# Pairing the softmax normalisation of even and odd heads in the attention pipeline, and the engine of the HGRN2 query-by-gate product

A Trainium2 kernel in Tile, reviewed for correctness before it was run.

## The reference

~~~python
import jax, jax.numpy as jnp
from jax import lax
import numpy as np
D_MODEL = 1024
BATCH = 1
SEQ = 512
DEPTH = 1
HG_HEADS = 4
HG_HD = 128
HG_WIDTH = HG_HEADS * HG_HD
HG_CHUNK = 64
NSA_HEADS = 8
NSA_KV_HEADS = 2
NSA_HD = 64
NSA_GROUP = NSA_HEADS // NSA_KV_HEADS
NSA_WIDTH = NSA_HEADS * NSA_HD
NSA_KV_WIDTH = NSA_KV_HEADS * NSA_HD
N_BRANCH = 3
CMP_BLOCK = 32
CMP_STRIDE = 16
CMP_HIDDEN = 256
SLC_BLOCK = 64
SLC_TOPK = 16
SLC_Q_CHUNK = 64
WIN = 512
WIN_Q_BLOCK = 128
MIX_WIDTH = HG_WIDTH + NSA_WIDTH
ROPE_DIM = NSA_HD // 4
ROPE_THETA = 500000.0
D_FF = 2816
CONV_W = 3
EPS = 1e-6
NEG = -1e30
IN_SIZES = [HG_WIDTH] * 4 + [NSA_WIDTH] + [NSA_KV_WIDTH] * 6 + [N_BRANCH * NSA_HEADS]
IN_COLS = sum(IN_SIZES)
kernel_name = "hymba_hgrn2_nsa_convffn_adaln"
def rmsnorm(x, g):
    xf = x.astype(jnp.float32)
    y = xf * lax.rsqrt(jnp.mean(xf * xf, axis=-1, keepdims=True) + EPS)
    return (y * g.astype(jnp.float32)).astype(x.dtype)
def rope_partial(x, pos):
    half = ROPE_DIM // 2
    inv = ROPE_THETA ** (-jnp.arange(half, dtype=jnp.float32) * 2.0 / ROPE_DIM)
    ang = pos.astype(jnp.float32)[:, None, :, None] * inv
    cos, sin = jnp.cos(ang), jnp.sin(ang)
    xf = x.astype(jnp.float32)
    x1, x2, rest = xf[..., :half], xf[..., half:ROPE_DIM], xf[..., ROPE_DIM:]
    out = jnp.concatenate([x1 * cos - x2 * sin, x2 * cos + x1 * sin, rest], axis=-1)
    return out.astype(x.dtype)
def to_heads(z, n, hd):
    B, T, _ = z.shape
    return z.reshape(B, T, n, hd).transpose(0, 2, 1, 3)
def hgrn2(q_pre, f_pre, i_pre, g_pre, lb, norm_g):
    B, T, _ = q_pre.shape
    f32 = jnp.float32
    nc = T // HG_CHUNK
    zf = f_pre.astype(f32)
    lbf = lb.astype(f32)
    logf = jnp.logaddexp(jnp.log(lbf), jnp.log1p(-lbf) + jax.nn.log_sigmoid(zf))
    k = (1.0 - lbf) * jax.nn.sigmoid(-zf)
    q = jax.nn.silu(q_pre.astype(f32))
    v = i_pre.astype(f32)
    def chunked(z):
        return z.reshape(B, nc, HG_CHUNK, HG_HEADS, HG_HD).transpose(1, 0, 3, 2, 4)
    qc, kc, vc = chunked(q), chunked(k), chunked(v)
    bc = jnp.cumsum(chunked(logf), axis=-2)
    causal = jnp.tril(jnp.ones((HG_CHUNK, HG_CHUNK), dtype=bool))
    def step(S, inp):
        qi, ki, vi, bi = inp
        o_inter = jnp.einsum('bhtk,bhkv->bhtv', qi * jnp.exp(bi), S)
        diff = bi[:, :, :, None, :] - bi[:, :, None, :, :]
        dec = jnp.where(causal[:, :, None], jnp.exp(jnp.minimum(diff, 0.0)), 0.0)
        A = jnp.einsum('bhtsk,bhsk->bhts', dec * qi[:, :, :, None, :], ki)
        o = o_inter + jnp.einsum('bhts,bhsv->bhtv', A, vi)
        bl = bi[:, :, -1:, :]
        S = jnp.exp(bl[:, :, 0, :])[..., None] * S + jnp.einsum('bhsk,bhsv->bhkv', ki * jnp.exp(bl - bi), vi)
        return S, o
    S0 = jnp.zeros((B, HG_HEADS, HG_HD, HG_HD), f32)
    _, o = lax.scan(step, S0, (qc, kc, vc, bc))
    o = o.transpose(1, 0, 3, 2, 4).reshape(B, T, HG_HEADS, HG_HD)
    g = jax.nn.silu(g_pre.astype(f32)).reshape(B, T, HG_HEADS, HG_HD)
    o = rmsnorm(o, norm_g) * g
    return o.reshape(B, T, HG_WIDTH).astype(q_pre.dtype)
def compress(blocks, pe, w1, w2):
    B, G, n, L, hd = blocks.shape
    flat = (blocks + pe).reshape(B, G, n, L * hd)
    return jax.nn.silu(flat @ w1) @ w2
def nsa(q_pre, kc_pre, vc_pre, ks_pre, vs_pre, kw_pre, vw_pre, g_pre, pos, q_g, k_g, pe, w1, w2):
    B, T, _ = q_pre.shape
    f32 = jnp.float32
    G, R, hd = NSA_KV_HEADS, NSA_GROUP, NSA_HD
    scale = NSA_HD ** -0.5
    tpos = jnp.arange(T)
    q = rope_partial(rmsnorm(to_heads(q_pre, NSA_HEADS, hd), q_g), pos).reshape(B, G, R, T, hd)
    k_c = rope_partial(rmsnorm(to_heads(kc_pre, G, hd), k_g[0]), pos)
    k_s = rope_partial(rmsnorm(to_heads(ks_pre, G, hd), k_g[1]), pos)
    k_w = rope_partial(rmsnorm(to_heads(kw_pre, G, hd), k_g[2]), pos)
    v_c, v_s, v_w = to_heads(vc_pre, G, hd), to_heads(vs_pre, G, hd), to_heads(vw_pre, G, hd)
    n_cmp = (T - CMP_BLOCK) // CMP_STRIDE + 1
    cidx = np.arange(n_cmp)[:, None] * CMP_STRIDE + np.arange(CMP_BLOCK)[None]
    k_cmp = compress(k_c[:, :, cidx], pe[0], w1[0], w2[0])
    v_cmp = compress(v_c[:, :, cidx], pe[1], w1[1], w2[1])
    s = jnp.einsum('bgrtd,bgnd->bgrtn', q, k_cmp).astype(f32) * scale
    cvalid = jnp.asarray(cidx[:, -1])[None, :] <= tpos[:, None]
    any_valid = jnp.any(cvalid, axis=-1, keepdims=True)
    p_cmp = jax.nn.softmax(jnp.where(cvalid, s, NEG), axis=-1) * any_valid
    o_cmp = jnp.einsum('bgrtn,bgnd->bgrtd', p_cmp.astype(v_cmp.dtype), v_cmp)
    nb = T // SLC_BLOCK
    n_sel = min(SLC_TOPK, nb)
    cst = np.arange(n_cmp) * CMP_STRIDE
    sst = np.arange(nb) * SLC_BLOCK
    ovl = np.clip(np.minimum(cst[:, None] + CMP_BLOCK, sst[None] + SLC_BLOCK)
                  - np.maximum(cst[:, None], sst[None]), 0, None) / CMP_BLOCK
    M = jnp.asarray(ovl, dtype=f32)
    imp = jnp.einsum('bgtn,nj->bgtj', p_cmp.sum(axis=2), M)
    cur = tpos // SLC_BLOCK
    j = jnp.arange(nb)
    forced = (j[None] == 0) | (j[None] == cur[:, None]) | (j[None] == cur[:, None] - 1)
    blk_causal = j[None] <= cur[:, None]
    imp = jnp.where(blk_causal, jnp.where(forced, jnp.inf, imp), -1.0)
    _, sel = lax.top_k(imp, n_sel)
    kb = k_s.reshape(B, G, nb, SLC_BLOCK, hd)
    vb = v_s.reshape(B, G, nb, SLC_BLOCK, hd)
    nq = T // SLC_Q_CHUNK
    q_ch = q.reshape(B, G, R, nq, SLC_Q_CHUNK, hd).transpose(3, 0, 1, 2, 4, 5)
    sel_ch = sel.reshape(B, G, nq, SLC_Q_CHUNK, n_sel).transpose(2, 0, 1, 3, 4)
    t_ch = tpos.reshape(nq, SLC_Q_CHUNK)
    gather = jax.vmap(jax.vmap(lambda blocks, ix: blocks[ix]))
    offs = jnp.arange(SLC_BLOCK)
    def sel_chunk(args):
        qc, ic, tc = args
        kg = gather(kb, ic)
        vg = gather(vb, ic)
        sc = jnp.einsum('bgrqd,bgqnld->bgrqnl', qc, kg).astype(f32) * scale
        kpos = ic[..., None] * SLC_BLOCK + offs
        m = kpos <= tc[None, None, :, None, None]
        sc = jnp.where(m[:, :, None], sc, NEG)
        shp = sc.shape
        p = jax.nn.softmax(sc.reshape(shp[:-2] + (shp[-2] * shp[-1],)), axis=-1).reshape(shp)
        return jnp.einsum('bgrqnl,bgqnld->bgrqd', p.astype(vg.dtype), vg)
    o_slc = lax.map(sel_chunk, (q_ch, sel_ch, t_ch))
    o_slc = o_slc.transpose(1, 2, 3, 0, 4, 5).reshape(B, G, R, T, hd)
    nwb = T // WIN_Q_BLOCK
    span = WIN + WIN_Q_BLOCK
    widx = np.arange(nwb)[:, None] * WIN_Q_BLOCK + np.arange(span)[None]
    padw = ((0, 0), (0, 0), (WIN, 0), (0, 0))
    kwin = jnp.pad(k_w, padw)[:, :, widx]
    vwin = jnp.pad(v_w, padw)[:, :, widx]
    qw = q.reshape(B, G, R, nwb, WIN_Q_BLOCK, hd)
    sw = jnp.einsum('bgrnqd,bgnkd->bgrnqk', qw, kwin).astype(f32) * scale
    kpos = jnp.asarray(widx - WIN)[:, None, :]
    qpos = (jnp.arange(nwb)[:, None] * WIN_Q_BLOCK + jnp.arange(WIN_Q_BLOCK)[None])[:, :, None]
    mw = (kpos <= qpos) & (qpos - kpos < WIN) & (kpos >= 0)
    pw = jax.nn.softmax(jnp.where(mw, sw, NEG), axis=-1)
    o_win = jnp.einsum('bgrnqk,bgnkd->bgrnqd', pw.astype(vwin.dtype), vwin).reshape(B, G, R, T, hd)
    gates = jax.nn.sigmoid(g_pre.astype(f32)).reshape(B, T, NSA_HEADS, N_BRANCH)
    gates = gates.transpose(0, 2, 1, 3).reshape(B, G, R, T, N_BRANCH)
    o = (gates[..., 0:1] * o_cmp.astype(f32) + gates[..., 1:2] * o_slc.astype(f32)
         + gates[..., 2:3] * o_win.astype(f32))
    o = o.reshape(B, NSA_HEADS, T, hd).transpose(0, 2, 1, 3).reshape(B, T, NSA_WIDTH)
    return o.astype(q_pre.dtype)
def causal_dwconv(u, w, b):
    T = u.shape[1]
    up = jnp.pad(u, ((0, 0), (CONV_W - 1, 0), (0, 0)))
    y = b
    for j in range(CONV_W):
        y = y + up[:, j:j + T] * w[j]
    return y
def setup_inputs(seed: int = 0) -> dict:
    key = jax.random.key(seed)
    ks = jax.random.split(key, 24)
    f32 = jnp.float32
    def nrm(k, shape, s):
        return jax.random.normal(k, shape, f32) * s
    return {
        "x": nrm(ks[0], (BATCH, SEQ, D_MODEL), 1.0),
        "c": nrm(ks[1], (BATCH, D_MODEL), 1.0),
        "positions": (jnp.arange(SEQ, dtype=jnp.int32)[None]
                      + jax.random.randint(ks[2], (BATCH, 1), 0, 4096, dtype=jnp.int32)),
        "w_ada": nrm(ks[3], (DEPTH, D_MODEL, 6 * D_MODEL), D_MODEL ** -0.5),
        "b_ada": nrm(ks[4], (DEPTH, 6 * D_MODEL), 0.02),
        "norm1_g": 1.0 + nrm(ks[5], (DEPTH, D_MODEL), 0.02),
        "w_in": nrm(ks[6], (DEPTH, D_MODEL, IN_COLS), D_MODEL ** -0.5),
        "lb_logits": nrm(ks[7], (DEPTH + 1, HG_WIDTH), 1.0),
        "hg_norm_g": 1.0 + nrm(ks[8], (DEPTH, HG_HD), 0.02),
        "q_norm_g": 1.0 + nrm(ks[9], (DEPTH, NSA_HD), 0.02),
        "k_norm_g": 1.0 + nrm(ks[10], (DEPTH, N_BRANCH, NSA_HD), 0.02),
        "pe_cmp": nrm(ks[11], (DEPTH, 2, CMP_BLOCK, NSA_HD), 0.02),
        "w_cmp1": nrm(ks[12], (DEPTH, 2, CMP_BLOCK * NSA_HD, CMP_HIDDEN), (CMP_BLOCK * NSA_HD) ** -0.5),
        "w_cmp2": nrm(ks[13], (DEPTH, 2, CMP_HIDDEN, NSA_HD), CMP_HIDDEN ** -0.5),
        "w_out": nrm(ks[14], (DEPTH, MIX_WIDTH, D_MODEL), MIX_WIDTH ** -0.5),
        "norm2_g": 1.0 + nrm(ks[15], (DEPTH, D_MODEL), 0.02),
        "w_up": nrm(ks[16], (DEPTH, D_MODEL, 2 * D_FF), D_MODEL ** -0.5),
        "conv_w": nrm(ks[17], (DEPTH, CONV_W, 2 * D_FF), CONV_W ** -0.5),
        "conv_b": nrm(ks[18], (DEPTH, 2 * D_FF), 0.02),
        "w_down": nrm(ks[19], (DEPTH, D_FF, D_MODEL), D_FF ** -0.5),
    }
def reference(x, c, positions, w_ada, b_ada, norm1_g, w_in, lb_logits, hg_norm_g, q_norm_g,
              k_norm_g, pe_cmp, w_cmp1, w_cmp2, w_out, norm2_g, w_up, conv_w, conv_b, w_down):
    offsets = np.cumsum(IN_SIZES)[:-1].tolist()
    lbs = jnp.cumsum(jax.nn.softmax(lb_logits.astype(jnp.float32), axis=0), axis=0)
    cs = jax.nn.silu(c)
    for l in range(DEPTH):
        mod = cs @ w_ada[l] + b_ada[l]
        sh1, sc1, gt1, sh2, sc2, gt2 = [m[:, None, :] for m in jnp.split(mod, 6, axis=-1)]
        h = rmsnorm(x, norm1_g[l]) * (1.0 + sc1) + sh1
        z = h @ w_in[l]
        (hq, hf, hi, hgt, nq_, kc_, vc_, ks_, vs_, kw_, vw_, ng_) = jnp.split(z, offsets, axis=-1)
        o_hg = hgrn2(hq, hf, hi, hgt, lbs[l], hg_norm_g[l])
        o_nsa = nsa(nq_, kc_, vc_, ks_, vs_, kw_, vw_, ng_, positions, q_norm_g[l], k_norm_g[l],
                    pe_cmp[l], w_cmp1[l], w_cmp2[l])
        mix = jnp.concatenate([o_hg, o_nsa], axis=-1) @ w_out[l]
        x = x + gt1 * mix
        h2 = rmsnorm(x, norm2_g[l]) * (1.0 + sc2) + sh2
        u = causal_dwconv(h2 @ w_up[l], conv_w[l], conv_b[l])
        a, v = jnp.split(u, 2, axis=-1)
        x = x + gt2 * ((jax.nn.silu(a) * v) @ w_down[l])
    return x
_drawn_inputs = setup_inputs
def setup_inputs(seed=0):
    import zlib
    import numpy as np
    out = dict(_drawn_inputs(seed))
    spreads = {}
    factors = {'norm1_g': 6.484,
     'hg_norm_g': 8.0,
     'q_norm_g': 8.0,
     'k_norm_g': 8.0,
     'pe_cmp': 64.0,
     'norm2_g': 17.031,
     'conv_b': 19.956}
    for name, (base, spread) in spreads.items():
        noise = np.random.default_rng([zlib.crc32(name.encode()), seed]).standard_normal(out[name].shape)
        drawn = base * np.exp(spread * noise) if base else spread * noise
        out[name] = __import__('jax').numpy.asarray(drawn.astype(out[name].dtype))
    for name, factor in factors.items():
        out[name] = (out[name] * factor).astype(out[name].dtype)
    return out
~~~

## The kernel before

This version passed the check below.

Parts that the change does not touch are left out, as marked.

~~~python
from contextlib import ExitStack
import numpy as np
import concourse.bass as bass
import concourse.tile as tile
from concourse import mybir
from concourse._compat import with_exitstack
F32 = mybir.dt.float32
F32R = mybir.dt.float32r
BF16 = mybir.dt.bfloat16
I32 = mybir.dt.int32
U8 = mybir.dt.uint8
AF = mybir.ActivationFunctionType
ALU = mybir.AluOpType
AX = mybir.AxisListType
PSUM = bass.MemoryType.PSUM
P = 128
T = 512
NT = T // P
D = 1024
KT = D // P
FF = 2816
NFF = FF // P
EPS = 1e-6
NEG = -1e30
HD = 64
NCMP = 31
WARM = 8
WARM2 = 8
NPE = 3
AHD = 3
WARM3 = 8
WARM4 = 6
PGP = 0
FLU = 1
FO = 1
FP1 = 4
FP3 = 6
LAG = 4
AN = 70
DN = 28
L1N = 46
L0N = 19
ADN = 44
LEVELS = (1, 2, 4, 8, 16, 32, 64)
C_IDENT = 0
C_LMASK = 128
C_CMASK = C_LMASK + sum(P // n for n in LEVELS)
C_CAUS = C_CMASK + NT * 32
C_BLK = C_CAUS + P
C_INV = C_BLK + 4
C_ANY = C_INV + 8
C_COLS = C_ANY + NT
ROPE_INV = [1.0, 0.1939227432012558, 0.03760603070259094, 0.007292664609849453,
# ... lines 54 to 74 left out
def hybrid_layer_kernel(ctx: ExitStack, tc: tile.TileContext, d: dict, out: bass.AP, dbg=None):
    nc = tc.nc
    ve, sc, gp, pe, sp = nc.vector, nc.scalar, nc.gpsimd, nc.tensor, nc.sync
    cst = ctx.enter_context(tc.tile_pool(name="cst", bufs=1))
    gran = ctx.enter_context(tc.tile_pool(name="gran", bufs=32))
    wp = ctx.enter_context(tc.tile_pool(name="wp", bufs=2))
    tp = ctx.enter_context(tc.tile_pool(name="tp", bufs=2))
    sm = ctx.enter_context(tc.tile_pool(name="sm", bufs=4))
    psum = ctx.enter_context(tc.tile_pool(name="psum", bufs=8, space=PSUM))
# ... lines 84 to 88 left out
    def G(shape, dt=F32, s="g"):
        return gran.tile([P] + list(shape), dt, tag="g", name=nm(s))
    def PS(s="ps"):
        return psum.tile([P, 512], F32, tag="b", name=nm(s))
    def TMP(shape, dt=F32, tag="tmp"):
# ... lines 94 to 96 left out
        if n > 256:
            return tp.tile(shape, dt, tag="t2", name=nm(tag), bufs=8)
        return tp.tile(shape, dt, tag="t1", name=nm(tag), bufs=4)
    def SM(shape, tag, dt=F32):
        return sm.tile(shape, dt, tag=tag, name=nm(tag))
# ... lines 102 to 110 left out
    def dump(name, ap):
        if dbg is not None:
            o = nc.dram_tensor("dbg_" + name, ap.shape, F32, kind="ExternalOutput").ap()
# ... lines 114 to 166 left out
    def issue():
        if len(issued) < len(loads):
            name, shape, pieces = loads[len(issued)]
            raw = wp.tile([P] + shape, F32, tag="raw", name=nm("raw"))
# ... lines 171 to 181 left out
    def parts(raw, eng=None, g=False):
        if g:
            hi, lo = (G(list(raw.shape)[1:], F32R, s="wg") for _ in range(2))
        else:
            hi = wp.tile(list(raw.shape), F32R, tag="whi", name=nm("whi"))
            lo = wp.tile(list(raw.shape), F32R, tag="wlo", name=nm("wlo"))
# ... lines 188 to 213 left out
    crow = cst.tile([8, P], F32, name="crow")
    sp.dma_start(crow, d["c"].rearrange("b (k p) -> (b k) p", p=P))
    cb = cst.tile([P, C_COLS], F32, name="cb")
# ... lines 217 to 219 left out
    vrow = cst.tile([72, P], F32, name="vrow")
# ... lines 221 to 242 left out
    def load_qf():
        k = len(raw_q)
        if k % 4 == 0:
            t = wp.tile([P, 4, 512], F32, tag="raw", name=nm("raw"))
# ... lines 247 to 257 left out
    posi = cst.tile([P, NT], I32, name="posi")
    sp.dma_start(posi, d["positions"].rearrange("b (i p) -> p (b i)", p=P))
    gains = cst.tile([P, 4, HD], F32, name="gains")
    sp.dma_start(gains[:, 0], d["q_norm_g"][0].partition_broadcast(P))
    sp.dma_start(gains[:, 1:4], d["k_norm_g"][0].partition_broadcast(P))
    hgg = cst.tile([P, 1], F32, name="hgg")
    sp.dma_start(hgg, d["hg_norm_g"].rearrange("b e -> e b"))
    ones = cst.tile([P, P], F32, name="ones")
# ... lines 266 to 271 left out
    mhalf = cst.tile([P, 16], F32, name="mhalf")
# ... lines 273 to 275 left out
    csig = cst.tile([P, 8], F32, name="csig")
    sc.activation(csig, vps[:, 0:8], AF.Tanh, scale=0.5)
    cs = cst.tile([P, 8], F32, name="cs")
    ve.scalar_tensor_tensor(cs, csig, 1.0, vps[:, 0:8], ALU.add, ALU.mult)
    ve.tensor_scalar(cs, cs, 0.5, None, ALU.mult)
    cs32 = cst.tile([P, KT, 32], F32, name="cs32")
    ve.tensor_copy(cs32, cs.unsqueeze(2).to_broadcast([P, KT, 32]))
    sel = cst.tile([P, 1], F32, name="sel")
# ... lines 284 to 291 left out
    vt = cst.tile([P, 72], F32, name="vt")
    ve.tensor_copy(vt, vps[:, 8:80])
    bsc1 = cst.tile([P, 8], F32, name="bsc1")
    ve.tensor_scalar(bsc1, vt[:, 8:16], 1.0, None, ALU.add)
    ss1 = cst.tile([P, NT], F32, name="ss1")
    rs1 = cst.tile([P, NT], F32, name="rs1")
    def rstd(o, s, scale, eps):
        n = s.shape[-1]
        ve.tensor_scalar(o, s, scale, eps, ALU.mult, ALU.add)
        gp.tensor_tensor(o, o, mhalf[:, 0:n], ALU.pow)
    xnT = [G([2, T], s="xnT") for _ in range(4)]
    def xn_flip(i):
        for half in range(2):
# ... lines 305 to 308 left out
            for e in range(2):
                src = ps[:, e * 256:e * 256 + 256].rearrange("p (k t) -> p k t", k=2)
                (sc.copy if e else ve.tensor_copy)(xnT[2 * half + e][:, :, i * P:(i + 1) * P], src)
    a1 = cst.tile([P, 8], F32, name="a1")
    sh1 = cst.tile([P, 8], F32, name="sh1")
# ... lines 314 to 329 left out
    def h_tile(k, adc):
# ... lines 331 to 334 left out
        xk = xnT[k // 2][:, k % 2]
        sc.activation(xk, xk, AF.Identity, bias=sh1[:, k:k + 1], scale=a1[:, k:k + 1])
        sc.copy(h[:, 0], xk)
        ve.tensor_tensor(h[:, 1], xk, f32(h[:, 0]), ALU.subtract)
        hT.append(h)
    identr = cst.tile([P, P], F32R, name="identr")
    onesr = cst.tile([P, P], F32R, name="onesr")
    identb = cst.tile([P, P], BF16, name="identb")
    causb = cst.tile([P, P], BF16, name="causb")
    bsc2 = cst.tile([P, 8], F32, name="bsc2")
    lbv = cst.tile([P, 4], F32, name="lbv")
    fc1 = cst.tile([P, 4], F32, name="fc1")
    fc2 = cst.tile([P, 4], F32, name="fc2")
    fc2n = cst.tile([P, 4], F32, name="fc2n")
    def gate_tables():
        gp.tensor_copy(identb, ident)
        gp.tensor_copy(causb, cb[:, C_CAUS:C_CAUS + P])
        sc.copy(identr, ident)
        sc.copy(onesr, ones)
        ve.tensor_scalar(bsc2, vt[:, 32:40], 1.0, None, ALU.add)
        ve.tensor_tensor(lbv, vt[:, 64:68], vt[:, 68:72], ALU.subtract)
        sc.activation(lbv, lbv, AF.Tanh, scale=0.5)
        ve.tensor_scalar(fc1, lbv, 0.25, 0.75, ALU.mult, ALU.add)
        ve.tensor_scalar(fc2, lbv, -0.25, 0.25, ALU.mult, ALU.add)
        ve.tensor_scalar(fc2n, fc2, -1.0, None, ALU.mult)
    sn = cst.tile([P, NT, 8], F32, name="sn")
    co = cst.tile([P, NT, 8], F32, name="co")
    ctab = G([NT, 4, HD], s="ctab")
    stab = cst.tile([P, NT, 4, 16], F32, name="stab")
    ang = cst.tile([P, NT, 8], F32, name="ang")
    def all_tables():
        yield
        gate_tables()
        yield
        gp.tensor_scalar(hgg, hgg, 0.5, None, ALU.mult)
        gp.tensor_scalar(gains[:, 0], gains[:, 0], HD ** -0.5, None, ALU.mult)
        sc.copy(ctab, gains.unsqueeze(1).to_broadcast([P, NT, 4, HD]))
        posf = cst.tile([P, NT], F32, name="posf")
# ... lines 373 to 375 left out
        rnd = cst.tile([P, NT, 8], F32, name="rnd")
        MAGIC = 12582912.0
# ... lines 378 to 394 left out
        sc.activation(sn, ang, AF.Sin)
        sc.activation(co, ang, AF.Sin, scale=0.5)
        ve.tensor_tensor(co, co, co, ALU.mult)
        ve.tensor_scalar(co, co, -2.0, 1.0, ALU.mult, ALU.add)
# ... lines 399 to 401 left out
        for hf in range(2):
            gn = gains[:, :, 8 * hf:8 * hf + 8].unsqueeze(1).to_broadcast(full)
            og = gains[:, :, 8 - 8 * hf:16 - 8 * hf].unsqueeze(1).to_broadcast(full)
            gp.tensor_tensor(ctab[:, :, :, 8 * hf:8 * hf + 8], gn, cbc, ALU.mult)
            gp.tensor_tensor(stab[:, :, :, 8 * hf:8 * hf + 8], og, sbc, ALU.mult)
        gp.tensor_scalar(stab[:, :, :, 0:8], stab[:, :, :, 0:8], -1.0, None, ALU.mult)
    tables = all_tables()
    def first_weights(k):
# ... lines 410 to 425 left out
    for i in range(NT):
        sq = TMP([P, D], BF16, tag="sq")
        sc.activation(sq, xs[i], AF.Square, accum_out=ss1[:, i:i + 1])
        rstd(rs1[:, i:i + 1], ss1[:, i:i + 1], 1.0 / D, EPS)
        if i:
# ... lines 431 to 442 left out
    for k in range(KT):
# ... lines 444 to 458 left out
        for i in range(NT):
            sl = slice(i * P, (i + 1) * P)
            if k == 0 and i == 1:
                row = ada_row(k + 1)
            if k + 1 < KT and i == (1 if k else 2):
                h_tile(k + 1, ada_col(k + 1, row))
                next(tables, None)
            mm3(accq[i], h[:, 0, sl], h[:, 1, sl], w[:, 0], w[:, 1], k == 0, k == KT - 1)
        for j in range(2):
            sl = slice(j * P, (j + 1) * P)
            mm3(accf[j], wfk[:, 0, k % 2, sl], wfk[:, 1, k % 2, sl], h[:, 0], h[:, 1], k == 0, k == KT - 1)
        if k + 1 < KT:
            w, wfk = wn, wfn
    def proj_tok(res, more=True):
        a = [PS("pt") for _ in range(2)]
        for r in range(2):
            hi, lo = next_parts(more or r == 0)
            for i in range(NT):
                sl = slice(i * P, (i + 1) * P)
                o = a[i // 2][:, i % 2 * 256:i % 2 * 256 + 256]
                for kk in range(4):
# ... lines 480 to 496 left out
    def prep(u):
# ... lines 498 to 527 left out
        if u is not None:
            ss = SM([P, t, g], "hss")
            ve.tensor_reduce(ss, sq, AX.X, ALU.add)
            r = SM([P, t, g], "hrs")
            rstd(r.rearrange("p t g -> p (t g)"), ss.rearrange("p t g -> p (t g)"), 1.0 / HD, EPS)
            cur = [u, r]
# ... lines 534 to 538 left out
    HG = [[None] * 3 for _ in range(2)]
    def hg_forget(pr, j, a):
        h = 2 * pr + j
        if j == 0:
            HG[pr][0] = G([2, T], s="hgT")
            HG[pr][1] = G([2, T], s="hgK")
        th = TMP([P, T])
        sc.activation(th, a, AF.Tanh, scale=0.5)
        ve.tensor_scalar(HG[pr][0][:, j], th, fc2[:, h:h + 1], fc1[:, h:h + 1], ALU.mult, ALU.add)
        k, t3 = (z.rearrange("p (i t) -> p i t", i=NT) for z in (HG[pr][1][:, j], th))
        ve.tensor_scalar(k[:, :, ::1 - 2 * j], t3, fc2n[:, h:h + 1], fc2[:, h:h + 1], ALU.mult, ALU.add)
    def hg_query(pr, j, a):
        if j == 0:
            HG[pr][2] = G([2, T], s="hgQ")
        th = TMP([P, T])
        sc.activation(th, a, AF.Tanh, scale=0.5)
        ve.scalar_tensor_tensor(HG[pr][2][:, j], th, 1.0, a, ALU.add, ALU.mult)
    def forgets():
        for j in range(2):
            hg_forget(0, j, accf[j])
        yield
    QS = []
# ... lines 561 to 576 left out
    KK = {}
    VV = G([NT, 2, 2, HD], s="VV")
    kva = {}
    def kv_unit(b, hb):
# ... lines 581 to 587 left out
        def flip_k(n):
            kd = n[2]
            ps = PS()
            for g in range(2):
                for t in range(2):
                    pe.transpose(ps[:, (2 * g + t) * P:(2 * g + t + 1) * P],
                                 kd[:, t, g].rearrange("p a e -> p (a e)"), ident)
            sl = slice(2 * hb, 2 * hb + 2)
            for g in range(2):
                split(KK[g, 0][:, sl, b], KK[g, 1][:, sl, b],
                      ps[:, g * 256:g * 256 + 256].rearrange("p (t n) -> p t n", t=2))
        return a[:, :, 0], 2 * hb, 2 + b, 2, copy_v, flip_k
    gates = cst.tile([P, NT, 24], F32, name="gates")
    kv2 = G([2, 2, 256], s="kv2")
    acca = []
    def proj_a():
        acca.extend(PS("acca") for _ in range(NT))
        for a in range(0, KT, 2):
            hi, lo = next_parts()
            for b in range(2):
                k = a + b
                for i in range(NT):
                    sl = slice(i * P, (i + 1) * P)
                    mm3(acca[i][:, 0:280], hT[k][:, 0, sl], hT[k][:, 1, sl], hi[:, b], lo[:, b],
                        k == 0, k == KT - 1)
                yield
    def a_unit(i):
        def copy_vg(n):
            th = SM([P, 24], "gth")
            sc.activation(th, acca[i][:, 256:280], AF.Tanh, scale=0.5)
            ve.tensor_scalar(gates[:, i], th, 0.5, 0.5, ALU.mult, ALU.add)
            vd = TMP([P, 2, 2, HD], tag="vd")
# ... lines 620 to 622 left out
        def flip_kv(n):
            ps = PS()
            for b in range(2):
                for g in range(2):
                    q = b * 2 + g
                    src = n[3][:, g] if b else n[2][:, 0, g]
                    pe.transpose(ps[:, q * P:(q + 1) * P], src.rearrange("p a e -> p (a e)"), ident)
            pv = ps.rearrange("p (q u two) -> p q u two", q=4, two=2)
# ... lines 631 to 646 left out
    pet = cst.tile([P, 32], F32, name="pet")
    KC = cst.tile([P, 2, 2, 32], F32R, name="KC")
    BD = cst.tile([P, 2, 4, HD], F32, name="BD")
    FL = []
    cps = []
    def cmp_flat():
# ... lines 653 to 655 left out
        for b in range(2):
            f = G([16, 2, 32], s="flat")
            gp.memset(f[:, :, :, 31:32], 0.0)
            for g in range(2):
                for m2 in range(2):
                    src = kv2[:, b, g, 8 * m2:8 * m2 + 248].rearrange("p (n m) -> p m n", m=8)
                    (gp if g else ve).tensor_tensor(f[:, 8 * m2:8 * m2 + 8, g, 0:31], src,
                                                    pet[:, b * 16 + 8 * m2:b * 16 + 8 * m2 + 8].unsqueeze(2)
                                                    .to_broadcast([P, 8, 31]), ALU.add)
            FL.append(f)
        cps.append(PS("cps"))
    def cmp_hidden(mq):
        w1 = take(f"w1{mq}")
        for m in range(4):
            for b in range(2):
                mm = 4 * mq + m
                pe.matmul(cps[0][64 * b:64 * b + 64, 0:256], FL[b][:, mm].rearrange("p g n -> p (g n)"),
                          w1[:, b, m], start=(mm == 0), stop=(mm == 15))
            yield
    def cmp_out():
        cth = TMP([P, 256], tag="cth")
        sc.activation(cth, cps[0][:, 0:256], AF.Tanh, scale=0.5)
        chs = TMP([P, 256], tag="chs")
        ve.scalar_tensor_tensor(chs, cth, 1.0, cps[0][:, 0:256], ALU.add, ALU.mult)
        yield
        ps = PS()
        for k in range(2):
            pe.transpose(ps[:, k * P:(k + 1) * P], chs[:, k * P:(k + 1) * P], ident)
        chT = TMP([P, 2, 64], tag="chT")
        chV = TMP([P, 2, 2, 4, 32], tag="chV")
        pv = ps[:, 0:256].rearrange("p (k b g n) -> p k b g n", k=2, b=2, g=2)
        ve.tensor_scalar(chT.rearrange("p k (g n) -> p k g n", g=2), pv[:, :, 0], 0.5, None, ALU.mult)
        for k in range(2):
            for g in range(2):
                ve.tensor_scalar(chV[:, k, g], pv[:, k, 1, g].unsqueeze(1).to_broadcast([P, 4, 32]), 0.5,
                                 None, ALU.mult)
        yield
        ps = PS()
        for k in range(2):
            pe.matmul(ps[:, 0:64], w2[:, k, 0:2].rearrange("p a e -> p (a e)"), chT[:, k], start=(k == 0),
                      stop=(k == 1))
        for g in range(2):
            o = ps[:, 64 + g * HD:64 + (g + 1) * HD]
            for k in range(2):
                pe.matmul(o, chV[:, k, g].rearrange("p r n -> p (r n)"), w2[:, k, 2],
                          start=(k == 0), stop=(k == 1))
        split(KC[:, :, 0], KC[:, :, 1], ps[:, 0:64].rearrange("p (g n) -> p g n", g=2))
        for g in range(2):
            ve.tensor_tensor(BD[:, g], ps[:, 64 + g * HD:64 + (g + 1) * HD].unsqueeze(1).to_broadcast([P, 4, HD]),
                             cb[:, C_BLK:C_BLK + 4].unsqueeze(2).to_broadcast([P, 4, HD]), ALU.mult)
        yield
    mixN = [None] * NT
    oTs = {}
    even = [None]
    def attn_units():
        us = []
        for i in range(NT):
            for h in range(0, 8, 2):
                us += [(i, h + a, bs) for bs in (((0, 1),) if i < 2 else ((0,), (1,))) for a in range(2)]
            if i:
                us += [(j, None, None) for j in ((0, 1) if i == 1 else (i,))]
        return us
    def cmp_scores(i):
        ps = PS("S")
        for h in range(8):
            g = h // 4
            pe.matmul(ps[:, h * 64:h * 64 + 64], QS[i][:, h], KC[:, g], start=True, stop=True)
        pv = ps.rearrange("p (h e n) -> p h e n", h=8, e=2)
        s3 = TMP([P, 8, 32], tag="sc3")
        ve.tensor_tensor(s3, pv[:, :, 0],
                         cb[:, C_CMASK + 32 * i:C_CMASK + 32 * i + 32].unsqueeze(1)
                         .to_broadcast([P, 8, 32]), ALU.add)
        ve.tensor_tensor(s3, pv[:, :, 1], s3, ALU.add)
        mx = SM([P, 8], "cmx")
        ve.tensor_reduce(mx, s3, AX.X, ALU.max)
        ve.tensor_tensor(s3, s3, mx.unsqueeze(2).to_broadcast([P, 8, 32]), ALU.subtract)
        sc.activation(s3, s3, AF.Exp)
        return s3
    def cmp_norm(i, s3):
        su = SM([P, 8], "csu")
        ve.tensor_reduce(su, s3, AX.X, ALU.add)
        ve.reciprocal(su, su)
        gv = gates[:, i].rearrange("p (h b) -> p h b", b=3)
        ve.scalar_tensor_tensor(su, su, cb[:, C_ANY + i:C_ANY + i + 1], gv[:, :, 0], ALU.mult, ALU.mult)
        ve.tensor_tensor(s3, s3, su.unsqueeze(2).to_broadcast([P, 8, 32]), ALU.mult)
    def scores(u):
        i, h, bs = u
        if h is None:
            return cmp_scores(i)
        g, W, n = h // 4, (i + 1) * P, len(bs)
        ps = PS("S")
        o = ps[:, 0:n * W].rearrange("p (b j t) -> p j b t", b=n, t=P)
        bsl = slice(bs[0], bs[0] + n)
        pe.matmul(o, QS[i][:, h], KK[g, 0][:, 0:i + 1, bsl], start=True, stop=False)
        pe.matmul(o, QS[i][:, h], KK[g, 1][:, 0:i + 1, bsl], start=False, stop=False)
        pe.matmul(o[:, i], identb, causb.unsqueeze(1).to_broadcast([P, n, P]), start=False, stop=True)
        mx = SM([P, 2], "mx")
        ve.tensor_reduce(mx[:, 0:n], ps[:, 0:n * W].rearrange("p (b w) -> p b w", b=n), AX.X, ALU.max,
                         negate=True)
        pt = TMP([P, 512], tag="pt")
        su = SM([P, 2], "su")
        for e in range(n):
            sl = slice(e * W, (e + 1) * W)
            sc.activation(pt[:, sl], ps[:, sl], AF.Exp, bias=mx[:, e:e + 1], accum_out=su[:, e:e + 1])
        return pt, su
    def weigh(u, st):
        i, h, bs = u
        if h is None:
            cmp_norm(i, st)
            return st
        pt, su = st
        W, n = (i + 1) * P, len(bs)
        gv = gates[:, i].rearrange("p (h b) -> p h b", b=3)
        ve.reciprocal(su[:, 0:n], su[:, 0:n])
        ve.tensor_tensor(su[:, 0:n], su[:, 0:n], gv[:, h, 1 + bs[0]:1 + bs[0] + n], ALU.mult)
        for e, b in enumerate(bs):
            sl = slice(e * W, (e + 1) * W)
            if b:
                sc.activation(pt[:, sl], pt[:, sl], AF.Copy, scale=su[:, e:e + 1])
            else:
                ve.tensor_scalar(pt[:, sl], pt[:, sl], su[:, e:e + 1], None, ALU.mult)
        return pt
    def flip(u, pt):
        i, h, bs = u
        ps = PS("F")
        n = 2 if h is None else len(bs) * (i + 1)
        src = pt.rearrange("p h n -> p (h n)") if h is None else pt
        for j in range(n):
            pe.transpose(ps[:, j * P:(j + 1) * P], src[:, j * P:(j + 1) * P], ident)
        pT = TMP([P, n * P], tag="pT")
        sc.copy(pT, ps[:, 0:n * P])
        return pT
    def values(u, pT):
        i, h, bs = u
        if h is None:
            for pr in range(4):
                g = pr // 2
                pe.matmul(oTs[i][:, pr],
                          BD[:, g, 2 * (pr % 2):2 * (pr % 2) + 2].rearrange("p a e -> p (a e)"),
                          pT[:, g * P:(g + 1) * P], start=False, stop=(pr == 3), skip_group_check=True)
            m = G([2, 4, P], F32R, s="mixN")
            split(m[:, 0], m[:, 1], oTs[i])
            mixN[i] = m
            return
        if h % 2 == 0:
            even[0] = pT
            return
        if h == 1 and bs[0] == 0:
            oTs[i] = PS("oT").rearrange("p (h t) -> p h t", h=4)
        g = h // 4
        for e, b in enumerate(bs):
            for j in range(i + 1):
                q = e * (i + 1) + j
                for r, src in ((0, even[0]), (64, pT)):
                    pe.matmul(oTs[i][r:r + 64, h // 2], VV[:, j, b, g], src[:, q * P:(q + 1) * P],
                              start=(h == 1 and b == 0 and j == 0), stop=False, skip_group_check=True)
    def attention():
        us = attn_units()
        n = len(us)
        st = {}
        for s in range(n + LAG + 1):
            if s < n:
                st[s] = scores(us[s])
            if 0 <= s - 1 < n:
                st[s - 1] = weigh(us[s - 1], st[s - 1])
            yield
            if 0 <= s - LAG < n:
                st[s - LAG] = flip(us[s - LAG], st[s - LAG])
            yield
            if 0 <= s - LAG - 1:
                values(us[s - LAG - 1], st.pop(s - LAG - 1))
    A1 = [None]
    def early_keys(KS, L):
        e = TMP([P, T], tag="hgE")
        (ps_, _), (js, _) = KS.ap[0], KS.ap[1]
        sc.copy(e.rearrange("p (n j l) -> p j n l", j=2, l=L),
                bass.AP(KS.tensor, KS.offset, [(ps_, P), (js + L, 2), (2 * L, T // (2 * L)), (1, L)]))
        return e
    def hg_levels(pr, res):
        TT, KS, QP = HG[pr]
        AD = G([2, NT, P], s="hgA")
        for j in range(2):
            ps = PS("lev")
            for i in range(NT):
                sl = slice(i * P, (i + 1) * P)
                pe.matmul(ps[:, sl], KS[:, j, sl], QP[:, j, sl], start=True, stop=True)
            yield
            ve.tensor_tensor(AD[:, j], ps.rearrange("p (i t) -> p i t", i=NT),
                             ident[:, ::1 - 2 * j].unsqueeze(1).to_broadcast([P, NT, P]), ALU.mult)
        (gp if pr else ve).tensor_tensor(QP, QP, TT, ALU.mult)
        tot = TT
        E = early_keys(KS, 1)
        yield
        yield
        yield
        L = 1
        while L < T:
            nb = T // (2 * L)
            qv, kv = (z.rearrange("p j (n two l) -> p j n two l", two=2, l=L) for z in (QP, KS))
            tv = tot[:, :, 0:2 * nb].rearrange("p j (n two) -> p j n two", two=2)
            if L < P:
                m0 = sum(512 // n for n in LEVELS if n < L)
                ps = PS("lev")
                pv = ps.rearrange("p (j i n l) -> p j i n l", j=2, i=NT, l=L)
                qt = QP.rearrange("p j (i n two l) -> p j i n two l", i=NT, two=2, l=L)
                for i in range(NT):
                    pe.matmul(pv[:, :, i], E[:, i * P:(i + 1) * P], qt[:, :, i, :, 1], start=True, stop=True)
                ve.tensor_tensor(kv[:, 0, :, 0], kv[:, 0, :, 0],
                                 tv[:, 0, :, 1].unsqueeze(2).to_broadcast([P, nb, L]), ALU.mult)
                k1 = KS[:, 1].rearrange("p (i n two l) -> p i n two l", i=NT, two=2, l=L)[:, :, :, 1]
                ve.tensor_tensor(k1, k1, tv[:, 1, :, 1].rearrange("p (i n) -> p i n", i=NT)[:, :, ::-1]
                                 .unsqueeze(3).to_broadcast([P, NT, 64 // L, L]), ALU.mult)
                if 2 * L < P:
                    E = early_keys(KS, 2 * L)
                yield
                ve.copy_predicated(AD.rearrange("p j i (n two l) -> p (j i n) two l", two=2, l=L)[:, :, 1],
                                   mask[:, m0:m0 + 512 // L].unsqueeze(2).to_broadcast([P, 512 // L, L]),
                                   ps.rearrange("p (n l) -> p n l", l=L))
            elif L == P:
                if A1[0] is None:
                    A1[0] = G([2, 2, 2, P], s="hgA1")
                ps = PS("lev")
                for j in range(2):
                    for a in range(2):
                        q = (j * 2 + a) * P
                        pe.matmul(ps[:, q:q + P], KS[:, j, 2 * a * P:(2 * a + 1) * P],
                                  QP[:, j, (2 * a + 1) * P:(2 * a + 2) * P], start=True, stop=True)
                yield
                sc.copy(A1[0][:, pr], ps.rearrange("p (j a t) -> p j a t", j=2, a=2))
                ve.tensor_tensor(kv[:, :, :, 0, :], kv[:, :, :, 0, :],
                                 tv[:, :, :, 1].unsqueeze(3).to_broadcast([P, 2, nb, L]), ALU.mult)
            else:
                A2 = G([2, 2, 2, P], s="hgA2")
                for j in range(2):
                    ps = PS("lev")
                    for a in range(2):
                        pe.matmul(ps[:, a * 256:a * 256 + 256], KS[:, j, a * P:(a + 1) * P],
                                  QP[:, j, 256:512], start=True, stop=True)
                    yield
                    sc.copy(A2[:, j], ps.rearrange("p (a i t) -> p a i t", a=2, i=2))
                res.extend([AD, A1[0][:, pr], A2])
            if 2 * L < T:
                ve.tensor_tensor(qv[:, :, :, 1, :], qv[:, :, :, 1, :],
                                 tv[:, :, :, 0].unsqueeze(3).to_broadcast([P, 2, nb, L]), ALU.mult)
                yield
                nt = TMP([P, 2, 256] if nb > 128 else [P, 2, 128], tag="hgtot")
                ve.tensor_tensor(nt[:, :, 0:nb], tv[:, :, :, 0], tv[:, :, :, 1], ALU.mult)
                tot = nt
# ... lines 904 to 906 left out
    HV = [None] * 2
    HGT = [None] * 2
# ... lines 909 to 912 left out
    def hg_value_odd():
# ... lines 914 to 926 left out
        for _ in proj_T(out):
            yield
            if vts:
                flip_out()
    def hg_gate_out(pr):
        def f(hb, a):
            if hb == 0:
                HGT[pr] = G([NT, 256], s="hgt")
            th = TMP([P, T])
            sc.activation(th, a, AF.Tanh, scale=0.5)
            ve.scalar_tensor_tensor(HGT[pr][:, 2 * hb:2 * hb + 2].rearrange("p i c -> p (i c)"), th, 1.0, a,
                                    ALU.add, ALU.mult)
        return f
# ... lines 940 to 942 left out
    def hg_mix(i):
        ps = PS("hgo")
        for h in range(4):
# ... lines 946 to 950 left out
            if i >= 2:
                blocks += [(0, A2[:, j, 0, i - 2]), (1, A2[:, j, 1, i - 2])]
            for n, (b, a) in enumerate(blocks):
                pe.matmul(ps[:, h * P:(h + 1) * P], a, HV[j][:, b, h // 2 * P:h // 2 * P + P],
                          start=(n == 0), stop=(n == len(blocks) - 1))
        sq = TMP([P, 512], tag="sqh")
        sc.activation(sq, ps, AF.Square)
        s = SM([P, 8], "hss")
        ve.tensor_reduce(s[:, 0:4], sq.rearrange("p (h e) -> p h e", h=4), AX.X, ALU.add)
        r = SM([P, 8], "hrs")
        rstd(r[:, 0:4], s[:, 0:4], 1.0 / P, 4.0 * EPS)
        on = TMP([P, 4, P], tag="on")
        ve.tensor_tensor(on, ps.rearrange("p (h e) -> p h e", h=4),
                         r[:, 0:4].unsqueeze(2).to_broadcast([P, 4, P]), ALU.mult)
        for pr in range(2):
            ve.tensor_tensor(on[:, 2 * pr:2 * pr + 2], on[:, 2 * pr:2 * pr + 2],
                             HGT[pr][:, i].rearrange("p (h e) -> p h e", h=2), ALU.mult)
        ons[i] = on
    def hg_flip(i):
# ... lines 970 to 974 left out
        pv = ps.rearrange("p (h t) -> p h t", h=4)
        sc.activation(m[:, 0], pv, AF.Copy, scale=hgg)
        ve.scalar_tensor_tensor(m[:, 1], pv, hgg, f32(m[:, 0]), ALU.mult, ALU.subtract)
        mixH[i] = m
    def ada_quarter(s, q):
        raw = wp.tile([P, KT, 256], F32, tag="aw", name=nm("aw"), bufs=1)
# ... lines 981 to 990 left out
    def ada_rows(s, res):
        for q in range(4):
            raw, sums = yield from ada_quarter(s, q)
            sl = slice(q * 256, q * 256 + 256)
            hl = TMP([P, 2, 256], F32R, tag="rhl")
            hi, lo = hl[:, 0], hl[:, 1]
            sc.activation(hi, sums, AF.Copy, scale=1.0 / 32)
            ve.scalar_tensor_tensor(lo, sums, 1.0 / 32, f32(hi), ALU.mult, ALU.subtract)
            yield
            yield
# ... lines 1001 to 1004 left out
            yield
    def ada_cols(s, dst, bias, gain=None):
        for q in range(4):
            raw, sums = yield from ada_quarter(s, q)
            sc.activation(raw[:, 0], sums, AF.Copy, scale=1.0 / 32)
            yield
            yield
            ps = PS()
            for k in range(2):
                pe.matmul(ps[:, k:k + 1], raw[:, 0, k * P:(k + 1) * P], ones[:, 0:1], start=True, stop=True)
            sl = slice(2 * q, 2 * q + 2)
            ve.tensor_tensor(dst[:, sl], ps[:, 0:2], bias[:, sl], ALU.add)
            if gain is not None:
                ve.tensor_tensor(dst[:, sl], dst[:, sl], gain[:, sl], ALU.mult)
            yield
    def ada_last(s, res):
        aw = wp.tile([P, 4, 512], F32, tag="aw", name=nm("aw"), bufs=1)
        sums = []
        for q in range(2):
            acc = aw[:, 2 + q]
            c0 = s * D + q * 512
            gp.memset(acc, 0.0)
            sp.dma_start(acc[0:1], d["b_ada"][:, c0:c0 + 512])
            for k in range(KT):
                raw = aw[:, k % 2]
                sp.dma_start(raw, ada_view[:, k, c0:c0 + 512])
                gp.tensor_tensor(raw, raw, cs[:, k:k + 1].to_broadcast([P, 512]), ALU.mult)
                gp.tensor_tensor(acc, acc, raw, ALU.add)
                yield
            hi = TMP([P, 512], F32R, tag="rhi")
# ... lines 1035 to 1045 left out
    KN, KH = (4, 5, 6, 7), (0, 1, 2, 3)
# ... lines 1047 to 1054 left out
    def out_mm(i, c, ks):
        if (i, c) not in ohs:
            ohs[i, c] = PS("oh")
        for k in ks:
            m = (mixN if k > 3 else mixH)[i]
            mm3(ohs[i, c], m[:, 0, k % 4], m[:, 1, k % 4], *wo[c, k], k == KN[0], k == KH[-1])
    a2 = cst.tile([P, 8], F32, name="a2")
    sh2 = cst.tile([P, 8], F32, name="sh2")
# ... lines 1063 to 1094 left out
    ss2 = cst.tile([P, NT, 2], F32, name="ss2")
    rs2 = cst.tile([P, NT], F32, name="rs2")
    hxs = {}
    def out_sum(i, half):
        cols = slice(half * 512, half * 512 + 512)
        tt = TMP([P, T])
        ve.tensor_tensor(tt, ohs.pop((i, half)), gt1[:, cols], ALU.mult)
        ve.tensor_tensor(x1[i][:, cols], x1[i][:, cols], tt, ALU.add)
        sq = TMP([P, T], tag="sq")
        sc.activation(sq, x1[i][:, cols], AF.Square, accum_out=ss2[:, i, half:half + 1])
    def out_norm(i):
        ve.tensor_tensor(ss2[:, i, 0:1], ss2[:, i, 0:1], ss2[:, i, 1:2], ALU.add)
        rstd(rs2[:, i:i + 1], ss2[:, i, 0:1], 1.0 / D, EPS)
    def out_scale(i):
        hxs[i] = G([D], s="hx")
        for h in range(2):
            sl = slice(512 * h, 512 * h + 512)
            ve.tensor_scalar(hxs[i][:, sl], x1[i][:, sl], rs2[:, i:i + 1], None, ALU.mult)
    hps = {}
# ... lines 1114 to 1121 left out
    def h2_scale(half):
        t = h2t[half] = TMP([P, 4, P], tag="h2t")
        for k in range(4):
            kk = half * 4 + k
            pk = hps[half][:, k * P:(k + 1) * P]
            if half:
                ve.tensor_scalar(t[:, k], pk, a2[:, kk:kk + 1], sh2[:, kk:kk + 1], ALU.mult, ALU.add)
            else:
                sc.activation(t[:, k], pk, AF.Identity, bias=sh2[:, kk:kk + 1], scale=a2[:, kk:kk + 1])
    def h2_split(i):
        if not h2T:
            h2T.extend((G([2, T], F32R, s="h2h"), G([2, T], F32R, s="h2l")) for _ in range(KT // 2))
        sl = slice(i * P, (i + 1) * P)
        for q, (hi, lo) in enumerate(h2T):
            split(hi[:, :, sl], lo[:, :, sl], h2t[q // 2][:, q % 2 * 2:q % 2 * 2 + 2])
    cv = cst.tile([P, 176], F32, name="cv")
    crws = []
    def conv_load():
        cw = d["conv_w"].rearrange("b j (k p) -> (b j k) p", p=P)
        for r in range(2):
            crw = TMP([88, P], tag="crow")
            if r == 0:
                sp.dma_start(crw, cw[0:88])
            else:
                sp.dma_start(crw[0:44], cw[88:132])
                sp.dma_start(crw[44:88], d["conv_b"].rearrange("b (k p) -> (b k) p", p=P))
            crws.append(crw)
    def conv_weights():
        for r, crw in enumerate(crws):
            ps = PS()
            pe.transpose(ps[:, 0:88], crw, ident[0:88, 0:88])
# ... lines 1153 to 1183 left out
    wts = {}
    def up_mm(st, sl, ks=range(KT)):
        if st not in us:
            us[st] = PS("u")
            if st not in wts:
                wts[st] = next_parts()
        hi, lo = wts[st]
        for k in ks:
            mm3(us[st][:, sl], hi[:, k], lo[:, k], h2T[k // 2][0][:, k % 2, sl], h2T[k // 2][1][:, k % 2, sl], k == 0,
                k == KT - 1)
    def up_post(st):
        f, s = divmod(st, 2)
        u = us.pop(st)
        c = s * NFF + f
        y = TMP([P, T], tag="y")
        sc.activation(y, u, AF.Identity, bias=cv[:, 132 + c:133 + c], scale=cv[:, 88 + c:89 + c])
        ve.scalar_tensor_tensor(y[:, 1:], u[:, :T - 1], cv[:, 44 + c:45 + c], y[:, 1:], ALU.mult, ALU.add)
        ve.scalar_tensor_tensor(y[:, 2:], u[:, :T - 2], cv[:, c:c + 1], y[:, 2:], ALU.mult, ALU.add)
# ... lines 1202 to 1204 left out
        else:
            gp.tensor_tensor(ys[0], ys[0], y, ALU.mult)
            if f < NFF - 2:
                g = G([2, T], F32R, s="gT")
                g = (g[:, 0], g[:, 1])
            elif f < NFF - 1:
                g = wp.tile([P, 4, T], F32R, tag="aw", name=nm("g20"), bufs=1)
                g = (g[:, 0], g[:, 1])
            else:
                g = (TMP([P, T], F32R, tag="ghi"), TMP([P, T], F32R, tag="glo"))
            split(g[0], g[1], ys[0])
            gT.append(g)
    gt2 = wp.tile([P, D], F32, tag="xin", name="gt2", bufs=1)
    ada2 = ada_last(5, gt2)
    lo_half, hi_half, full = slice(0, 256), slice(256, 512), slice(0, 512)
    nst = 2 * NFF
    for i in range(NT):
# ... lines 1222 to 1246 left out
    up_post(0)
    for st in range(3, nst):
        up_mm(st, full)
        up_post(st - 2)
        next(ada2, None)
# ... lines 1252 to 1276 left out
_INS = ["x", "c", "positions", "w_ada", "b_ada", "norm1_g", "w_in", "lb_logits", "hg_norm_g", "q_norm_g",
        "k_norm_g", "pe_cmp", "w_cmp1", "w_cmp2", "w_out", "norm2_g", "w_up", "conv_w", "conv_b", "w_down"]
def kernel(**inputs):
# ... lines 1280 to 1283 left out
    for name in _INS + ["consts"]:
        a = shape_constants() if name == "consts" else np.ascontiguousarray(inputs[name])
        arrays[f"in_{name}"] = a
        d[name] = nc.dram_tensor(f"in_{name}", a.shape, mybir.dt.from_np(a.dtype), kind="ExternalInput").ap()
    out = nc.dram_tensor("out_x", (1, T, D), F32, kind="ExternalOutput").ap()
# ... lines 1289 to 1293 left out
~~~

## The change

The attention units come in even and odd head pairs, and each unit used to compute its own reciprocal, gate product and row scaling. The change puts the exponential sums of both heads into one small tile. The reciprocal and gate product then run once per pair, when the odd head is weighed, which halves the number of tiny vector instructions. The product of queries and forget gates in `hg_levels` also moves to the vector engine for both head pairs, where an elementwise multiply is faster.

~~~diff
--- before.py
+++ after.py
@@ -705,9 +705,9 @@
                              cb[:, C_BLK:C_BLK + 4].unsqueeze(2).to_broadcast([P, 4, HD]), ALU.mult)
         yield
     mixN = [None] * NT
     oTs = {}
-    even = [None]
+    even, first, sums = [None], [None], [None]
     def attn_units():
         us = []
         for i in range(NT):
             for h in range(0, 8, 2):
@@ -752,29 +752,35 @@
         mx = SM([P, 2], "mx")
         ve.tensor_reduce(mx[:, 0:n], ps[:, 0:n * W].rearrange("p (b w) -> p b w", b=n), AX.X, ALU.max,
                          negate=True)
         pt = TMP([P, 512], tag="pt")
-        su = SM([P, 2], "su")
+        if h % 2 == 0:
+            sums[0] = SM([P, 2, 2], "su")
+        su = sums[0]
         for e in range(n):
             sl = slice(e * W, (e + 1) * W)
-            sc.activation(pt[:, sl], ps[:, sl], AF.Exp, bias=mx[:, e:e + 1], accum_out=su[:, e:e + 1])
+            sc.activation(pt[:, sl], ps[:, sl], AF.Exp, bias=mx[:, e:e + 1], accum_out=su[:, h % 2, e:e + 1])
         return pt, su
     def weigh(u, st):
         i, h, bs = u
         if h is None:
             cmp_norm(i, st)
             return st
+        if h % 2 == 0:
+            first[0] = st[0]
+            return st[0]
         pt, su = st
         W, n = (i + 1) * P, len(bs)
         gv = gates[:, i].rearrange("p (h b) -> p h b", b=3)
-        ve.reciprocal(su[:, 0:n], su[:, 0:n])
-        ve.tensor_tensor(su[:, 0:n], su[:, 0:n], gv[:, h, 1 + bs[0]:1 + bs[0] + n], ALU.mult)
-        for e, b in enumerate(bs):
-            sl = slice(e * W, (e + 1) * W)
-            if b:
-                sc.activation(pt[:, sl], pt[:, sl], AF.Copy, scale=su[:, e:e + 1])
-            else:
-                ve.tensor_scalar(pt[:, sl], pt[:, sl], su[:, e:e + 1], None, ALU.mult)
+        ve.reciprocal(su[:, :, 0:n], su[:, :, 0:n])
+        ve.tensor_tensor(su[:, :, 0:n], su[:, :, 0:n], gv[:, h - 1:h + 1, 1 + bs[0]:1 + bs[0] + n], ALU.mult)
+        for a, p_ in enumerate((first[0], pt)):
+            for e, b in enumerate(bs):
+                sl = slice(e * W, (e + 1) * W)
+                if b:
+                    sc.activation(p_[:, sl], p_[:, sl], AF.Copy, scale=su[:, a, e:e + 1])
+                else:
+                    ve.tensor_scalar(p_[:, sl], p_[:, sl], su[:, a, e:e + 1], None, ALU.mult)
         return pt
     def flip(u, pt):
         i, h, bs = u
         ps = PS("F")
@@ -841,9 +847,9 @@
                 pe.matmul(ps[:, sl], KS[:, j, sl], QP[:, j, sl], start=True, stop=True)
             yield
             ve.tensor_tensor(AD[:, j], ps.rearrange("p (i t) -> p i t", i=NT),
                              ident[:, ::1 - 2 * j].unsqueeze(1).to_broadcast([P, NT, P]), ALU.mult)
-        (gp if pr else ve).tensor_tensor(QP, QP, TT, ALU.mult)
+        ve.tensor_tensor(QP, QP, TT, ALU.mult)
         tot = TT
         E = early_keys(KS, 1)
         yield
         yield
~~~

## The check

The check is the build for the chip, then a run in the instruction-level simulator with its race detector on. The run must end, and the outputs must be finite and agree with the reference within bounds. The ways it can end:

A. it passes
B. a data race: two accesses to the same memory (SBUF, PSUM or DRAM) that nothing orders, a PSUM bank conflict among them
C. a semaphore race: a wait that different increments can meet, or an increment or clear that is not ordered with a wait and can change what the wait sees
D. deadlock or hang: instructions wait on each other for ever, whether the build finds the cycle, the simulator stops, or the run times out
E. NaN or inf turns up in an output or on the way
F. wrong values: finite, but they differ from the reference by more than the check allows
G. a read of memory that was never written or still holds another tile's data, or an access out of bounds
H. the build refuses the kernel: no space, an operand or instruction that the hardware rules do not allow, or a check of the builder such as low-precision accumulation
I. the chip stops the program with an error

## The review, before the run

**Pair order across the software pipeline (highest risk).** `attn_units` always emits `h + a` for `a in range(2)` with the same `bs`. An even unit at index k is therefore followed directly by its odd partner at k+1, and the `(j, None, None)` units fall only after all heads of an `i`.

- Step k: `scores` makes a new `sums[0]`.
- Step k+1: `scores` of the odd head takes the same tile, then `weigh` of the even head sets `first[0] = st[0]`.
- Step k+2: `scores` of the next even head rebinds `sums[0]` before `weigh` of the odd head runs. That `weigh` takes `su` from its own tuple, `pt, su = st`, so it still holds the old tile. `first[0]` is still the even `pt`, since the next even `weigh` comes at step k+3.

Compression units return before touching `sums` or `first` in both functions.

**Scaling before the transposes.** `flip` of the even unit runs at step k+LAG = k+4. Its scaling is now traced at k+2 instead of k+1, still earlier in program order. Tile sees the in-place write to `p_` before the transpose reads it and orders the two.

**Return types.** The even `weigh` returns `st[0]`, the `pt` tile that `flip` expects. The odd one returns its own `pt`.

**Writes and reads of `su`.** With n=2 the four `accum_out` writes fill `su[:, 0, 0:2]` and `su[:, 1, 0:2]`. With n=1 they fill `[:, 0, 0]` and `[:, 1, 0]`, and every read is through `su[:, :, 0:n]` or `su[:, a, e:e+1]` with e < n. The unwritten column is never read. The ACT writes, the in-place DVE reciprocal and product, and the ACT and DVE scalar reads are all accesses to one tile that Tile tracks.

**Gate slice.** `gv` is [P, 8, 3]. For odd h, `h - 1:h + 1` picks even then odd, matching index `a`. The branch range `1 + bs[0]:1 + bs[0] + n` is the old one. Both operands are [P, 2, n]. `W` and `bs` are equal within the pair, so `sl` is valid for both tiles.

**Slots.** `su` has 4 buffers. A tile lives from step k to k+2, and the next one is first written at k+2, so at most two are live. `pt` is still first written in `scores` and last read in `flip`, so the order and lifetimes of its shared 8-buffer `t2` tag do not change. By program order there are at most five `pt` and two `pT` tiles live from attention when `scores` allocates, as before. PSUM tiles also keep their first writes and last readers, so a new slot cycle is unlikely. Yield counts are unchanged, so interleaving with other generators is unchanged.

**Space.** `su` grows from 8 to 16 bytes per partition. With Tile's 32-byte padding per partition the allocation does not grow.

**Names.** The visible `sums` in `ada_rows`, `ada_cols` and `ada_last` are locals of those functions and do not rebind the outer list. `first_weights` is a different name. A rebinding of `first` or `sums` at kernel level in the omitted lines would break the closures, but nothing shown suggests one.

**`hg_levels`.** `ve.tensor_tensor(QP, QP, TT, ALU.mult)` has two SBUF inputs that both start at partition 0. The in-place pattern is identical to the one already used for `pr == 0`. The preceding matmul reads of `QP` and the later reads are ordered by Tile as before. It is the same fp32 multiply.

**Numerics.** The maximum, the exponent, the sum, the reciprocal and the product are per head as before, only batched. Each tile is scaled exactly once.

The place that deserves the least trust is the state kept in `first[0]` and `sums[0]` between `scores` and `weigh`. The step trace above closes it.

Chances: A 94%, B 1%, C 0.5%, D 1%, E 0.5%, F 1.5%, G 0.5%, H 0.8%, I 0.2%.

Forecast: A.

## The result

The version passed the check.

## An earlier try

An earlier version of this change read memory that it had not written, or went out of bounds:

~~~text
RuntimeError: Attempt to read data for sbuf tensor su_256_1544 (id: 252) accessed memory that's partially uninitialized
~~~

From that version to this one:

~~~diff
--- before.py
+++ after.py
@@ -753,40 +753,40 @@
         ve.tensor_reduce(mx[:, 0:n], ps[:, 0:n * W].rearrange("p (b w) -> p b w", b=n), AX.X, ALU.max,
                          negate=True)
         pt = TMP([P, 512], tag="pt")
         if h % 2 == 0:
             sums[0] = SM([P, 2, 2], "su")
         su = sums[0]
         for e in range(n):
             sl = slice(e * W, (e + 1) * W)
             sc.activation(pt[:, sl], ps[:, sl], AF.Exp, bias=mx[:, e:e + 1], accum_out=su[:, h % 2, e:e + 1])
-        return pt
+        return pt, su
     def weigh(u, st):
         i, h, bs = u
         if h is None:
             cmp_norm(i, st)
             return st
         if h % 2 == 0:
-            first[0] = st
-            return st
-        su = sums[0]
+            first[0] = st[0]
+            return st[0]
+        pt, su = st
         W, n = (i + 1) * P, len(bs)
         gv = gates[:, i].rearrange("p (h b) -> p h b", b=3)
         ve.reciprocal(su[:, :, 0:n], su[:, :, 0:n])
         ve.tensor_tensor(su[:, :, 0:n], su[:, :, 0:n], gv[:, h - 1:h + 1, 1 + bs[0]:1 + bs[0] + n], ALU.mult)
-        for a, pt in enumerate((first[0], st)):
+        for a, p_ in enumerate((first[0], pt)):
             for e, b in enumerate(bs):
                 sl = slice(e * W, (e + 1) * W)
                 if b:
-                    sc.activation(pt[:, sl], pt[:, sl], AF.Copy, scale=su[:, a, e:e + 1])
+                    sc.activation(p_[:, sl], p_[:, sl], AF.Copy, scale=su[:, a, e:e + 1])
                 else:
-                    ve.tensor_scalar(pt[:, sl], pt[:, sl], su[:, a, e:e + 1], None, ALU.mult)
-        return st
+                    ve.tensor_scalar(p_[:, sl], p_[:, sl], su[:, a, e:e + 1], None, ALU.mult)
+        return pt
     def flip(u, pt):
         i, h, bs = u
         ps = PS("F")
         n = 2 if h is None else len(bs) * (i + 1)
         src = pt.rearrange("p h n -> p (h n)") if h is None else pt
         for j in range(n):
             pe.transpose(ps[:, j * P:(j + 1) * P], src[:, j * P:(j + 1) * P], ident)
         pT = TMP([P, n * P], tag="pT")
         sc.copy(pT, ps[:, 0:n * P])
~~~

## Which parts matter

Each of these was run through the same check:

- the change without its part at lines 756 to 759 (from `su = SM([P, 2], "su")`) of the kernel before: was refused by the build ("IndexError: too many indices for AP: access pattern is 2-dimensional, but 3 were indexed /   line 122, in emit: next(e[2]) /   line 1077, in part: if next(g, g) is g:")
- the change without its part at lines 766 to 766 (from `pt, su = st`) of the kernel before: was refused by the build ("AssertionError: tensor_tensor free size mismatch: AP[0] has 4 elements per partition, AP[2] has 0 elements per partition /   line 122, in emit: next(e[2]) /   line 1076, in part: if next(g, g) is g:")

## Why

**The sums tile has to travel with its unit.** In `attention`, step s runs `scores(us[s])` before `weigh(us[s - 1], ...)`. Take an even head at unit k and its partner at k+1. The odd head is weighed at step k+2, after `scores` of unit k+2 has run.

If that unit is the next even head, `sums[0] = SM([P, 2, 2], "su")` has already rebound the list entry. The passing version is immune because `scores` ends in `return pt, su` and the odd branch begins with `pt, su = st`. The tuple keeps the pair's own tile.

**The earlier try decides this point.** It returned only `pt` and read `su = sums[0]` inside `weigh`. The first three units are heads 0, 1 and 2 of `i = 0`, so already at step 2 the odd `weigh` got the tile of the pair after it. Only `su[:, 0, 0:2]` of that tile had been written by `accum_out`. The reciprocal over `su[:, :, 0:n]` also covered row 1, and the simulator reported memory that was "partially uninitialized". Without that refusal, the in-place reciprocal would also have spoiled the next pair's even sums (not run).

**`first[0]` may stay a shared cell.** It is set by the even `weigh` at step k+1 and read by the odd one at k+2. The next even `weigh` comes at k+3 at the earliest. Setter and reader are both calls of `weigh`, so the early call to `scores` cannot disturb it.

**Scaling still precedes the transposes.** The even tile is scaled at step k+2, one step later than before, and `flip` reads it at k+4 because `LAG = 4`. Within a step `weigh` comes before `flip`, so `LAG = 2` would still keep this order. With `LAG = 1` the even tile would be transposed unscaled (neither was run).

**The early return and the gate slice belong together.** Without the part at line 766, head 0 reached `gv[:, h - 1:h + 1, ...]`, a slice from -1 to 1 over eight heads, which is empty. The build said "AP[2] has 0 elements per partition" against 4, the 2 × 2 sums. With the return in place only odd h arrives, and rows h-1 and h line up with index `a`.

**The tile's shape.** The run without lines 756 to 759 kept both `SM([P, 2], "su")` and the two-index `accum_out`, so the three-index slice `su[:, :, 0:n]` in `weigh` failed with "too many indices for AP". For `i >= 2` each unit has one branch, so column 1 of `su` is never written. Every read stops at `0:n`, which keeps it out. Reading the whole tile there would again be a read of bytes that this tile never wrote (not run).

**Slots.** At most two `su` tiles are live against four buffers. `pt` is still first written in `scores` and last read in `flip`, so the `t2` order is unchanged.

**The engine move.** `ve.tensor_tensor(QP, QP, TT, ALU.mult)` is the form the first head pair already used, and both inputs start at partition 0.

**Not settled.** No run isolates the engine move, and none shows a speed gain. The check's bounds are not shown, so its margin is unknown.

## On a chip

The VectorE page of the Trainium skill (VectorE: DVE Perf Modes) reports that on trn2, under the default relaxed ordering, a `[P,1]` statistic from `tensor_reduce` used as the next vector instruction's scalar is read stale when no semaphore separates the two. The new chain of reciprocal, product and per-partition scaling therefore depends on the waits Tile inserts, as the old chain did. No chip run is shown, so that and the hoped-for time saving stay open.

## The review in hindsight

The forecast was right. The deciding step was the trace of step k+2: "`scores` of the next even head rebinds `sums[0]` before `weigh` of the odd head runs. That `weigh` takes `su` from its own tuple, `pt, su = st`, so it still holds the old tile." This is the hazard that stopped the earlier try, found from the order of calls in `attention`.

The check on `su[:, :, 0:n]` closed the second way to read unwritten bytes. The gate-slice line noted that h is odd there, and the run without the early return shows that this condition is needed. No real flaw stands out. One addition would have helped: the timing argument needs `LAG` to be at least 2, where the review only gives the distance for `LAG = 4`.

## What to carry to other kernels

When work is moved from one stage of a software-pipelined loop to another, write out the calls of each stage in one step and check every shared Python cell against that order. A cell set in an early stage and read in a later one may already belong to the next item; pass the tile along in the item's own state, as the fixed version does. When two units are merged into one operation, check that the slice is valid for every unit that can reach it, and that each read of the shared tile covers only bytes that one or other of the two units has already written.
